# A change to a kernel

A Trainium2 kernel in Tile. Each change is traced through the code before it is run; then its result is given, and at the end why.

## The inputs

From the reference program:

~~~python
D_MODEL = 1024
BATCH = 1
SEQ = 1024
DEPTH = 1
N_META = 16
HGRN_HEAD_V = 128
HGRN_WIDTH = D_MODEL // 2
HGRN_HEADS = HGRN_WIDTH // HGRN_HEAD_V
HGRN_EXPAND = 128
HGRN_KDIM = HGRN_HEADS * HGRN_EXPAND
CHUNK = 64
POOL_WINDOWS = (2, 4, 8, 16)
POOL_GROUPS = len(POOL_WINDOWS)
POOL_WIDTH = D_MODEL // 2
POOL_GROUP_DIM = POOL_WIDTH // POOL_GROUPS
D_FF = 2816
CONV_WIDTH = 3
EPS = 1e-6
LOG_FLOOR = 1e-30
SPLITS = (HGRN_KDIM, HGRN_KDIM, HGRN_WIDTH, HGRN_WIDTH, POOL_WIDTH, D_MODEL, D_MODEL)
IN_COLS = sum(SPLITS)
kernel_name = "hybrid_hgrn2_pool_convffn_trunk"
_drawn_inputs = setup_inputs
def setup_inputs(seed: int = 0) -> dict:
    key = jax.random.key(seed)
    ks = jax.random.split(key, 24)
    nrm = lambda k, shape, s: jax.random.normal(k, shape, jnp.float32) * s
    gain = lambda k, shape: 1.0 + nrm(k, shape, 0.05)
    return {
        "x": nrm(ks[0], (BATCH, SEQ, D_MODEL), 1.0),
        "meta_tokens": nrm(ks[1], (N_META, D_MODEL), 1.0),
        "mix_norm_pre": gain(ks[2], (DEPTH, D_MODEL)),
        "mix_norm_post": gain(ks[3], (DEPTH, D_MODEL)),
        "w_in": nrm(ks[4], (DEPTH, D_MODEL, IN_COLS), D_MODEL ** -0.5),
        "hgrn_lower_bounds": nrm(ks[5], (DEPTH, HGRN_KDIM), 0.5),
        "hgrn_out_norm": gain(ks[6], (DEPTH, HGRN_WIDTH)),
        "w_branch_hgrn": nrm(ks[7], (DEPTH, HGRN_WIDTH, D_MODEL), HGRN_WIDTH ** -0.5),
        "pool_proj": nrm(ks[8], (DEPTH, POOL_GROUPS, POOL_GROUP_DIM, POOL_GROUP_DIM), POOL_GROUP_DIM ** -0.5),
        "pool_scale": gain(ks[9], (DEPTH, POOL_WIDTH)),
        "w_branch_pool": nrm(ks[10], (DEPTH, POOL_WIDTH, D_MODEL), POOL_WIDTH ** -0.5),
        "w_out": nrm(ks[11], (DEPTH, D_MODEL, D_MODEL), D_MODEL ** -0.5),
        "ffn_norm_pre": gain(ks[12], (DEPTH, D_MODEL)),
        "ffn_norm_post": gain(ks[13], (DEPTH, D_MODEL)),
        "ffn_w_gate": nrm(ks[14], (DEPTH, D_MODEL, D_FF), D_MODEL ** -0.5),
        "ffn_w_up": nrm(ks[15], (DEPTH, D_MODEL, D_FF), D_MODEL ** -0.5),
        "ffn_conv_w": nrm(ks[16], (DEPTH, CONV_WIDTH, D_FF), CONV_WIDTH ** -0.5),
        "ffn_conv_b": nrm(ks[17], (DEPTH, D_FF), 0.02),
        "ffn_w_down": nrm(ks[18], (DEPTH, D_FF, D_MODEL), D_FF ** -0.5),
    }
def setup_inputs(seed=0):
    import zlib
    import numpy as np
    out = dict(_drawn_inputs(seed))
    spreads = {}
    factors = {'ffn_conv_b': 4.908}
    for name, (base, spread) in spreads.items():
        noise = np.random.default_rng([zlib.crc32(name.encode()), seed]).standard_normal(out[name].shape)
        drawn = base * np.exp(spread * noise) if base else spread * noise
        out[name] = __import__('jax').numpy.asarray(drawn.astype(out[name].dtype))
    for name, factor in factors.items():
        out[name] = (out[name] * factor).astype(out[name].dtype)
    return out
~~~

## The kernel

This version passes the check below. Parts that the changes do not touch are left out, as marked.

~~~python
from contextlib import ExitStack, nullcontext
import concourse.bass as bass
import concourse.tile as tile
from concourse import mybir
from concourse.masks import make_identity
from concourse._compat import with_exitstack
F32 = mybir.dt.float32
F32R = mybir.dt.float32r
U8 = mybir.dt.uint8
AF = mybir.ActivationFunctionType
ALU = mybir.AluOpType
P = 128
D = 1024
SEQ = 1024
NM = 16
L = SEQ + NM
KD = D // P
HALO = 2
T0 = NM - HALO
TQ = L - T0
CW = TQ // 3
TILES = ((0, 1), (2, 3, 4), (5, 6, 7))
KS = (range(8), range(7, -1, -1), range(8))
LAST = 2
LATE_ON_POOL = tuple(HALO + i * P for i in (4, 5, 6))
SEAM = (("W", "W", "W", "W", "W", "W", "0.take", "1.take 0.add W 0.square m.join 0.norm 1.add 1.square 1.norm"),
        ("", "0.feat | W 1.load", "W 1.feat m.joined m.take", "W m.add m.square", "W m.norm", "W", "m.feat 2.take 2.add", "2.square 3.take 2.norm 3.add", "W 3.square 4.take 3.norm 4.add 4.square 4.norm"),
        ("2.load", "W 2.feat", "W", "3.feat W quarters", "4.feat W 4.sums 4.t2 4.neg", "W 4.t1 4.b22",
         "5.take 4.d3 5.add 4.t3", "5.square 6.take 5.norm 6.add 4.t4", ""))
SEAM4 = ("6.square 5.feat 7.take 6.norm 7.add", "7.square 5.sums 7.norm", "6.feat 5.t2 5.neg 6.sums", "", "7.feat 6.t2 6.neg 7.sums", "7.t2 5.t1 6.t1", "", "7.neg 7.t1 5.b22", "6.b22 5.d3 6.d3 7.b22", "5.t3 7.d3 6.t3 7.t3 5.t4 6.t4 7.t4")
HEADS = 4
NCH = 8
FF = 2816
KF = FF // P
POOL_WINDOWS = (2, 4, 8, 16)
EPS = 1e-6
LOG_FLOOR = 1e-30
KT = 6
HT = 514
HN = HT - HALO
HP = 528
HO = 16 - HALO
EARLY = 4
BEGUN_GATES = 6
SUMS_AT = {5: (2,), 6: (2, 1), 8: (3,), 9: (1,), 11: (4,), 13: (3,), 14: (1,), 15: (4,), 16: (0,), 17: (0,)}
FM_SLOTS = 26
LP = 1088
U0 = LP - L
NRAW = 3
ZA = 4
# ... lines 51 to 57 stand in the diff
CH_Q = [(0, CW), (CW, CW), (2 * CW, CW)]
class Traced:
    def __init__(self, engine):
        self.engine, self.last = engine, None
    def __getattr__(self, name):
        method = getattr(self.engine, name)
        if not callable(method) or name == "dma_start":
            return method
        def issue(*a, **k):
            self.last = method(*a, **k)
            return self.last
        return issue
@with_exitstack
def trunk_kernel(ctx: ExitStack, tc: tile.TileContext, x, meta_tokens, mix_norm_pre,
                 mix_norm_post, w_in, hgrn_lower_bounds, hgrn_out_norm, w_branch_hgrn,
                 pool_proj, pool_scale, w_branch_pool, w_out, ffn_norm_pre, ffn_norm_post,
                 ffn_w_gate, ffn_w_up, ffn_conv_w, ffn_conv_b, ffn_w_down, out):
    nc = tc.nc
    act, dve, pool_e, pe = Traced(nc.scalar), Traced(nc.vector), nc.gpsimd, nc.tensor
    cnt = [0]
    const = ctx.enter_context(tc.tile_pool(name="const", bufs=1))
    upool = ctx.enter_context(tc.tile_pool(name="upool", bufs=2))
    wst = ctx.enter_context(tc.tile_pool(name="wst", bufs=3))
    PSUM = bass.MemoryType.PSUM
    stage = {}
    def open_pool(key, bufs, space=bass.MemoryType.SB):
        stage[key] = ExitStack()
        cnt[0] += 1
        stage[key, "p"] = stage[key].enter_context(
            tc.tile_pool(name=f"{key}{cnt[0]}", bufs=bufs, space=space, reuse_waits="tile"))
    def close_pool(*keys):
        for key in keys:
            stage[key].close()
    dram = ctx.enter_context(tc.tile_pool(name="dram", bufs=1, space=bass.MemoryType.DRAM))
    def nm(s):
        cnt[0] += 1
        return f"{s}_{cnt[0]}"
    def slot(n, dtype=F32, name="s"):
        return stage["fm", "p"].tile([P, n], dtype, tag="fm", name=nm(name), padded_shape=[P, LP])
    def ubig(dtype, name, n=KD * LP):
        return upool.tile([P, n], dtype, tag="u", name=nm(name), padded_shape=[P, KD * LP])
    def bank(name="ps"):
        return stage["ps", "p"].tile([P, 512], F32, tag="ps", name=nm(name))
    def pair(name):
        return stage["pf", "p"].tile([P, 1024], F32, tag="pf", name=nm(name))
    def pair_banks(name="pt"):
        t = pair(name)
        return t[:, :512], t[:, 512:]
    def wraw_tile():
        return wst.tile([P, 1024], F32, tag="wraw", name=nm("wraw"), bufs=NRAW)
    def small(shape, name, tag, bufs=4):
        return sm.tile(shape, F32, tag=tag, name=nm(name), bufs=bufs)
    def rr(a):
        return a.bitcast(F32)
    open_pool("fm", FM_SLOTS)
    stage["sm"] = ExitStack()
    sm = stage["sm"].enter_context(tc.tile_pool(name="sm", bufs=4))
    open_pool("ps", 8, PSUM)
    grow = slot(P, name="grow")
    nc.scalar.dma_start(grow[:KD], mix_norm_pre.rearrange("o (k p) -> (o k) p", p=P) if len(mix_norm_pre.shape) == 2
                        else mix_norm_pre.rearrange("(k p) -> k p", p=P))
    eps_t = const.tile([P, 1], F32, name="eps_t")
    dve.memset(eps_t, EPS)
    act.activation(small([P, 1], "std", "ns"), eps_t, AF.Sqrt)
    ident = const.tile([P, P], F32, name="ident")
# ... lines 123 to 140 left out
        raw = wst.tile([P, n_k * n_c], F32, tag="wraw", name=nm("wraw"), bufs=NRAW, padded_shape=[P, 1024])
# ... lines 142 to 158 left out
    class Loader:
        def __init__(self, srcs, get=wsplit, first=None):
            self.srcs, self.get, self.got, self.at = srcs, get, [], 0
            self.ahead(first)
        def ahead(self, n=None):
            while len(self.got) < min(len(self.srcs), self.at + (n or AHEAD)):
                self.got += self.get(*self.srcs[len(self.got)])
        def next(self):
            self.at += 1
            return self.got[self.at - 1]
# ... lines 169 to 179 left out
    def proj_parts(w, col, n_k, xs, chunks, ws=None, name="pj", by_bank=0, cuts=(), ks=None):
# ... lines 181 to 184 left out
        for at, k in enumerate(ks or range(n_k - by_bank)):
# ... lines 186 to 198 left out
    class Strassen:
# ... lines 200 to 212 left out
        def ahead(self, n):
            while len(self.got) < min(len(self.seq), self.at + n):
                i = len(self.got)
                if i % 2 == 0 and i // 2 < len(self.kept):
                    parts_, tags = self.kept[i // 2]
                    both = [wst.tile([P, 1024], F32R, tag=t, name=nm(t), bufs=NRAW if t == "wraw" else 3) for t in tags]
                    for t, src in zip(both, parts_):
                        self.loaded = nc.sync.dma_start(rr(t), src)
                    for j in range(2):
                        self.got.append([t[:, j * 512 : j * 512 + 512].rearrange("p (k c) -> p k c", k=4) for t in both])
# ... lines 223 to 231 left out
                self.got.append((hi, lo))
# ... lines 233 to 238 left out
        def load_unit(self, u):
# ... lines 240 to 243 left out
            for h in range(2):
# ... lines 245 to 247 left out
                ab.append(v)
# ... lines 249 to 258 left out
        def operand(self, u, p):
            if (u, "first") in self.raws and p in ("P1", "P2"):
                return self.raws[u, "first"][p == "P2"]
            if p in ("P1", "P2", "P4"):
                return self.raws[u, "raw"][("P1", "P2", "P4").index(p)]
            return self.sums[u][("P5", "P6", "P7", "P3").index(p)]
# ... lines 265 to 308 left out
        def rest(self, u, between=None, load=None):
            def then(p):
                for f in (between or {}).get(p, ()):
# ... lines 312 to 330 left out
        def finish(self, at=0):
# ... lines 332 to 339 left out
    class Gates:
# ... lines 341 to 344 left out
        def __init__(self, units, run, early, quarters, base, halo, put):
# ... lines 346 to 354 left out
            self.when, self.ends = {"P6": [], "P5": []}, []
# ... lines 356 to 366 left out
        def load_unit(self, u):
# ... lines 368 to 371 left out
            for h in range(2):
# ... lines 373 to 375 left out
                ab.append(v)
            self.raws[u, "raw"] = ab[0][:, :, :P], ab[0][:, :, P:], ab[1][:, :, :P], ab[1][:, :, P:]
        def operand(self, u, p, hi, lo):
            if (u, "first") in self.raws and p in ("P1", "P2"):
                src = self.raws[u, "first"][p == "P2"]
            else:
# ... lines 382 to 391 left out
                src = {"P1": a11, "P2": a12, "P4": a22, "P7": a21}.get(p)
# ... lines 393 to 396 left out
        def ahead(self, n):
            while len(self.got) < min(len(self.seq), self.step + n):
# ... lines 399 to 405 left out
                self.got.append((hi, lo))
        def product(self, u, p, onto=None):
            assert self.seq[self.step] == (u, p)
            x = pair(p) if onto is None else onto
            self.step += 1
            whi, wlo = self.got[self.step - 1]
            q = self.MOVING[p]
            c0, o0, n = self.span(u, p) if p != "P7" else (0, self.inner(u), HN)
            cuts = [(c0, o0, 512 - o0), (c0 + 512 - o0, 512, n - 512 + o0)][: 1 + (n + o0 > 512)]
            go = dict(skip_group_check=onto is not None)
            for k in range(4):
                xh, xl = (self.bq[q + h][k * len(self.bq[q + h]) // 4] for h in "hl")
                kk = k % xh.shape[1]
                xh, xl = xh[:, kk, :], xl[:, kk, :]
                for c, o, w in cuts:
                    d = x[:, o : o + w]
                    pe.matmul(d, whi[:, k, :], xh[:, c : c + w], start=(k == 0 and onto is None), stop=False, **go)
                    pe.matmul(d, whi[:, k, :], xl[:, c : c + w], start=False, stop=False, **go)
                for c, o, w in cuts:
                    pe.matmul(x[:, o : o + w], wlo[:, k, :], xh[:, c : c + w], start=False, stop=(k == 3), **go)
            return x
        def span(self, u, p="P1"):
            if p in self.SECOND:
                return 0, 0, HN
            n = self.halo(u)
            return self.base - n, (512 - HN // 2 - n if n else 0), n + HN
        def inner(self, u):
            return 512 - HN // 2 if self.halo(u) else 0
        def at(self, u, x, p="P1"):
            if p == "P7":
                return x[:, self.inner(u) : self.inner(u) + HN]
            _, o, n = self.span(u, p)
            return x[:, o : o + n]
        def out(self, u, i, h):
            n = HN if h else HN + self.halo(u)
            if self.units_kind(u) == "V":
                if (u, i) not in self.outs:
                    self.outs[u, i] = slot(NM + L, name="vz")
                t0 = NM + (HF if h else 0)
                return self.outs[u, i][:, t0 : t0 + n]
            if (u, "h", h) not in self.outs:
                self.outs[u, "h", h] = slot(2 * HP, name="go")
            return self.outs[u, "h", h][:, i * HP : i * HP + n]
        def share(self, e, i, n, name):
            if (e, name) not in self.shared:
                self.shared[e, name] = slot(2 * HP, name=name)
            return self.shared[e, name][:, i * HP : i * HP + n]
        def begin(self, e):
            xs = []
            n = [self.span(e + i)[2] for i in range(2)]
            for i in range(2):
                xs.append(self.product(e + i, "P1"))
                self.p1s[e + i] = self.share(e // 2, i, n[i], "p1")
                act.copy(self.p1s[e + i], self.at(e + i, xs[i]))
                self.ahead(self.lead)
                yield
            for i in range(2):
                u = e + i
                self.product(u, "P2", xs[i])
                self.outs[u, "c11"] = self.share(e // 2, i, n[i], "c11")
                self.put(u, 0, 0, self.at(u, xs[i]), None, self.outs[u, "c11"])
                self.ahead(self.lead)
                yield
        def rest(self, u, load=None):
            begun = u < self.early
            x = None
            def end(p=None):
                if u == self.run[-1] and p == "P6":
                    load_ahl()
                self.then()
                self.ahead(self.lead)
                if self.when.get(p):
                    self.when[p].pop(0)()
                self.background()
            if not begun:
                c11 = self.out(u, 0, 0)
                x = self.product(u, "P1")
                act.copy(c11, self.at(u, x))
                end()
                y = self.product(u, "P2")
                self.put(u, 0, 0, c11, self.at(u, y), c11)
                end()
            x = self.product(u, "P6", x)
            c12, c22 = self.out(u, 0, 1), self.out(u, 1, 1)
            n = self.halo(u)
            xo = self.at(u, x)[:, n:]
            if begun:
                p1 = self.p1s[u]
                dve.tensor_tensor(c12, p1[:, n:], xo, ALU.add)
            else:
                act.copy(c12, xo)
            end("P6")
            z = self.product(u, "P5")
            if begun:
                dve.tensor_tensor(c22, p1[:, n:], self.at(u, z, "P5"), ALU.add)
            else:
                act.copy(c22, self.at(u, z, "P5"))
            end("P5")
            self.product(u, "P7", x)
            self.put(u, 1, 1, c22, self.at(u, x, "P7"), c22)
            end()
            self.product(u, "P3", z)
            self.put(u, 0, 1, c12, self.at(u, z, "P3"), c12)
            if load is not None:
                self.load_unit(load)
            end()
            self.product(u, "P4", x)
            c21 = self.out(u, 1, 0)
            if begun:
                self.put(u, 1, 0, p1, self.at(u, x), c21)
            else:
                self.put(u, 1, 0, self.at(u, x), None, c21)
            end()
    def halves_tmp(n):
        t = slot(8 * n, name=nm("tt"))
        return [t[:, i * 4 * n : (i + 1) * 4 * n].rearrange("p (k t) -> p k t", k=4) for i in range(2)]
    def parts(q, d, bq):
        n = 4 // len(bq[q])
        return [(slice(i * n, (i + 1) * n), t[:, :, d]) for i, t in enumerate(bq[q])]
    def put(q, src, d, eng, bq=None):
        for (ks, hi), (_, lo) in zip(parts(q + "h", d, bq or fq), parts(q + "l", d, bq or fq)):
            act.copy(hi, src[:, ks])
            eng.tensor_tensor(lo, src[:, ks], rr(hi), ALU.subtract)
    def row_rstd(ssq, rows, tag):
        std = small([P, 1], "std", tag + "s")
        act.activation(std[:rows], ssq[:rows], AF.Sqrt, bias=eps_t[:rows], scale=1.0 / D)
        rstd = small([P, 1], "rstd", tag + "r")
        dve.reciprocal(rstd[:rows], std[:rows])
        return rstd
    def norm_steps(row, rows, gbc):
        ssq = small([P, 1], "ssq", "nq")
        un = slot(D, name="un")
        act.activation(un[:rows], row[:rows], AF.Square, accum_out=ssq[:rows])
        rstd = row_rstd(ssq, rows, "n")
        yield un
        for j in range(2):
            n = slice(j * 512, (j + 1) * 512)
            dve.scalar_tensor_tensor(un[:rows, n], row[:rows, n], rstd[:rows], gbc[:rows, n], ALU.mult, ALU.mult)
            yield un
# ... lines 545 to 567 left out
    row_tiles = [(0, NM)] + [(NM + P * i, P) for i in range(NCH)]
    def load_row(t0, rows):
        row = slot(D, name="row")
        src = meta_tokens[:, :] if t0 == 0 else x[0, t0 - NM : t0 - NM + rows, :]
        loaded_row.append(nc.sync.dma_start(row[:rows], src))
# ... lines 573 to 581 left out
    rows_in.append(load_row(*vtiles[1]))
# ... lines 583 to 587 left out
    NPR = 4 * KF + 3 * HEADS
    for at, n, src in ((0, 3 * KF, ffn_conv_w[0].rearrange("j (f p) -> (j f) p", p=P)),
                       (3 * KF, KF, ffn_conv_b[0].rearrange("(f p) -> f p", p=P)),
                       (4 * KF, HEADS, hgrn_lower_bounds[0].rearrange("(h p) -> h p", p=P)),
                       (4 * KF + HEADS, HEADS, hgrn_out_norm[0].rearrange("(h p) -> h p", p=P)),
                       (4 * KF + 2 * HEADS, HEADS, pool_scale[0].rearrange("(h p) -> h p", p=P))):
# ... lines 594 to 597 left out
    lbt, ong, psc = (par[:, 4 * KF + i * HEADS : 4 * KF + (i + 1) * HEADS] for i in range(3))
    lb = const.tile([P, HEADS], F32, name="lb")
    oml = const.tile([P, HEADS], F32, name="oml")
    def params():
# ... lines 602 to 604 left out
        gam = const.tile([P, HEADS], F32, name="gam")
        gsum = const.tile([P, HEADS], F32, name="gsum")
# ... lines 607 to 618 left out
    def split_wi(raw):
# ... lines 620 to 625 left out
        wi.append((hi, lo))
# ... lines 627 to 665 left out
    vd = dram.tile([NCH, P, 512], F32, name="vscr")
# ... lines 667 to 671 left out
    SB = 32
    masks = {}
    mbase = const.tile([P, SB], U8, name="mbase")
# ... lines 675 to 678 left out
    pool_e.affine_select(out=mtmp, in_=mtmp, compare_op=ALU.is_ge, fill=0.0, base=0,
                         pattern=[[-2, P // 2], [0, 2]], channel_multiplier=1)
    pool_e.affine_select(out=mtmp, in_=mtmp, compare_op=ALU.is_ge, fill=0.0, base=0,
                         pattern=[[2, P // 2], [1, 2]], channel_multiplier=-1)
    for w in (P // 2, SB):
        pool_e.tensor_tensor(mtmp[:, :w], mtmp[:, :w], mtmp[:, w : 2 * w], ALU.add)
    pool_e.tensor_copy(mbase, mtmp[:, :SB])
    for i, h in enumerate(l for l in LEVELS if l < SB):
        mt = mtmps[:, P + i * P // 2 : P + (i + 1) * P // 2]
        pool_e.memset(mt, 1.0)
        pool_e.affine_select(out=mt, in_=mt, compare_op=ALU.is_ge, fill=0.0, base=0,
                             pattern=[[-2 * h, P // (2 * h)], [0, h]], channel_multiplier=1)
        pool_e.affine_select(out=mt, in_=mt, compare_op=ALU.is_ge, fill=0.0, base=h - 1,
                             pattern=[[2 * h, P // (2 * h)], [0, h]], channel_multiplier=-1)
        for w in (SB, SB // 2):
            pool_e.tensor_tensor(mt[:, :w], mt[:, :w], mt[:, w : 2 * w], ALU.add)
        masks[h] = const.tile([P, SB // 2], U8, name=f"mask{h}")
        pool_e.tensor_copy(masks[h], mt[:, : SB // 2])
    HF = NM + HN
    M0 = 2 * NM
    def V(c, h):
        return heads[h]["v"][:, c * P : (c + 1) * P]
    def blocks(t, lo, h):
        return t[:, lo : NM + L].rearrange("p (b two h) -> p b two h", two=2, h=h)
    heads = [dict() for _ in range(HEADS)]
    fdr, kdr = (dram.tile([HEADS, P, NM + L], F32, name=n) for n in ("fscr", "kscr"))
    kbdr = dram.tile([HEADS, P, SEQ], F32, name="kbscr")
    qdr = dram.tile([HEADS, P, TQ], F32, name="qscr")
    sgd, od, old = (dram.tile([HEADS, P, TQ], F32, name=n) for n in ("gscr", "oscr", "olscr"))
    def put_f(m, half, g):
        n = HN if half else HF
        both = slot(2 * HP, name="fk")
        f, k = both[:, :n], both[:, HP : HP + n]
        act.activation(f, g, AF.Sigmoid)
        act.activation(k, g, AF.Sigmoid, scale=-1.0)
        act.activation(f, f, AF.Identity, bias=lb[:, m : m + 1], scale=oml[:, m : m + 1])
        act.activation(k, k, AF.Copy, scale=oml[:, m : m + 1])
        t0 = NM + (HF if half else 0)
        f2, k2 = (t[:, n - HN :].rearrange("p (b two) -> p b two", two=2) for t in (f, k))
        kb = g[:, n - HN :]
        b2 = kb.rearrange("p (b two) -> p b two", two=2)
        def one():
            dve.tensor_scalar(f, f, LOG_FLOOR, None, ALU.max)
            act.copy(b2[:, :, 0], k2[:, :, 0])
            for t, d in ((f, fdr), (k, kdr)):
                nc.sync.dma_start(d[m][:, t0 : t0 + n], t)
                if not half:
                    nc.sync.dma_start(d[m][:, :NM], t[:, :NM])
        def two():
            dve.reciprocal(b2[:, :, 1], f2[:, :, 1])
            dve.tensor_tensor(b2[:, :, 1], b2[:, :, 1], k2[:, :, 1], ALU.mult)
            nc.sync.dma_start(kbdr[m][:, half * HN : half * HN + HN], kb)
        gates.later(one, two)
    def head_load(h):
        t = heads[h]
        for n_ in ("q", "kb", "f", "k"):
            t[n_] = slot(NM + L, name=n_)
        nc.sync.dma_start(t["f"], fdr[h])
        nc.sync.dma_start(t["q"][:, NM + T0 :], qdr[h])
        nc.sync.dma_start(t["kb"][:, M0:], kbdr[h])
        nc.sync.dma_start(t["k"], kdr[h])
    def head_steps(h):
        t = heads[h]
        f, k, kb, q = (t.pop(n_) for n_ in ("f", "k", "kb", "q"))
        q2, f2 = (t_[:, M0:].rearrange("p (b two) -> p b two", two=2) for t_ in (q, f))
# ... lines 744 to 750 stand in the diff
        yield
        def grow(lv):
            lo = 0 if lv < NM else M0
            kc, fc, qc, fq_ = blocks(k, lo, lv), blocks(f, lo, lv), blocks(q, M0, lv), blocks(f, M0, lv)
            n, nq = (NM + L - lo) // (2 * lv), SEQ // (2 * lv)
            dve.tensor_tensor(kc[:, :, 0, :], kc[:, :, 0, :], fc[:, :, 1, :1].to_broadcast([P, n, lv]), ALU.mult)
            if lv == 1:
                dve.tensor_tensor(q2, q2, fq_[:, :, 0, :].to_broadcast([P, nq, 2]), ALU.mult)
            else:
                dve.tensor_tensor(qc[:, :, 1, :], qc[:, :, 1, :], fq_[:, :, 0, :1].to_broadcast([P, nq, lv]), ALU.mult)
            dve.tensor_tensor(fc[:, :, 0, :1], fc[:, :, 0, :1], fc[:, :, 1, :1], ALU.mult)
        def level_mm(lv):
            ps = bank("sl")
            for c in range(NCH):
                t0 = M0 + c * P
                if lv >= SB:
                    for i in range(P // (2 * lv)):
                        s_, n = t0 + 2 * lv * i, 2 * lv * i
                        pe.matmul(ps[n : n + lv, c * lv : (c + 1) * lv], k[:, s_ : s_ + lv], q[:, s_ + lv : s_ + 2 * lv],
                                  start=True, stop=True)
                    continue
                for n in range(0, P, SB):
                    own = slice(t0 + n, t0 + n + SB)
                    rhs = q[:, own].rearrange("p (b two h) -> p b two h", two=2, h=lv)[:, :, 1, :]
                    pe.matmul(ps[n : n + SB, c * SB // 2 : (c + 1) * SB // 2], k[:, own], rhs, start=True, stop=True)
            return ps
        def level_out(lv, ps):
            if lv >= SB:
                o3 = sc.rearrange("p (c t) -> p c t", c=NCH)
                p3 = ps[:, : NCH * lv].rearrange("p (c h) -> p c h", c=NCH)
                for i in range(P // (2 * lv)):
                    n = 2 * lv * i
                    act.copy(o3[n : n + lv, :, n + lv : n + 2 * lv], p3[n : n + lv])
                return
            o4 = near.rearrange("p (c b two h) -> p c b two h", c=NCH, two=2, h=lv)[:, :, :, 1, :]
            p4 = ps[:, : NCH * SB // 2].rearrange("p (c b h) -> p c b h", c=NCH, h=lv)
            nb = SB // (2 * lv)
            m4 = masks[lv].rearrange("p (o b h) -> p o b h", o=1, h=lv).to_broadcast([P, NCH, nb, lv])
            dve.copy_predicated(o4, m4, p4)
        ps = bank("sb")
        for c in range(NCH):
            for n in range(0, P, SB):
                own = slice(M0 + c * P + n, M0 + c * P + n + SB)
                pe.matmul(ps[n : n + SB, c * SB : (c + 1) * SB], kb[:, own], q[:, own], start=True, stop=True)
        grow(1)
# ... lines 796 to 803 stand in the diff
                                  vd[:, :, h * P : (h + 1) * P].rearrange("c p v -> p c v"))
        for lv in LEVELS:
            ps = level_mm(lv)
            if lv == NM:
                for i in range(HALO):
                    pe.matmul(ps[:NM, 256 + i : 257 + i], k[:, i * NM : (i + 1) * NM],
                              q[:, NM + T0 + i : NM + T0 + i + 1], start=True, stop=True)
                act.copy(scm, ps[:NM, 256 : 256 + HALO])
            if lv == SB:
                pe.transpose(ps[:NM, 384:512], k[:, NM:M0], ident)
                pe.matmul(ps[:, 320 : 320 + HALO], vmeta, scm, start=True, stop=True)
                act.copy(ktm, ps[:NM, 384:512])
                act.copy(om, ps[:, 320 : 320 + HALO])
            grow(lv)
            level_out(lv, ps)
            if lv == SB // 2:
                for n in range(0, P, SB):
                    act.copy(sc.rearrange("p (c t) -> p c t", c=NCH)[n : n + SB, :, n : n + SB], n3[n : n + SB])
            yield
        kt = slot(NCH * P, name="kt")
        for j in range(2):
            pt = bank("pt")
            for i in range(4):
                t0 = M0 + (4 * j + i) * P
                pe.transpose(pt[:, i * P : (i + 1) * P], k[:, t0 : t0 + P], ident)
            act.copy(kt[:, j * 512 : (j + 1) * 512], pt)
            yield
        st = slot(NCH * P, name="st")
        for j in range(2):
            ps = bank("ds")
            if j == 0:
                pe.matmul(ps[:, :P], ktm, vmeta, start=True, stop=True)
            cs = range(3) if j == 0 else range(3, NCH - 1)
            for c in cs:
                i = (c + 1) % 4
                pe.matmul(ps[:, i * P : (i + 1) * P], kt[:, c * P : (c + 1) * P], V(c, h), start=True, stop=True)
            if j == 0:
                act.copy(st[:, :P], ps[:, :P])
            for c in cs:
                i, t0 = (c + 1) % 4, M0 + c * P
                dve.scalar_tensor_tensor(st[:, (c + 1) * P : (c + 2) * P], st[:, c * P : (c + 1) * P],
                                         f[:, t0 : t0 + 1], ps[:, i * P : (i + 1) * P], ALU.mult, ALU.add)
            yield
        o = slot(TQ, name="o")
        act.copy(o[:, :HALO], om)
        for j in range(2):
            ps = bank("po")
            for i in range(4):
                c = 4 * j + i
                t0 = M0 + c * P
                pe.matmul(ps[:, i * P : (i + 1) * P], V(c, h), sc[:, c * P : (c + 1) * P], start=True, stop=False)
                pe.matmul(ps[:, i * P : (i + 1) * P], st[:, c * P : (c + 1) * P], q[:, t0 : t0 + P],
                          start=False, stop=True)
            act.copy(o[:, HALO + j * 512 : HALO + (j + 1) * 512], ps)
            if j == 0:
                yield
        t.clear()
        sg = slot(TQ, name="sg")
        nc.sync.dma_start(sg, sgd[h])
        rs = slot(TQ, name="rs")
        act.activation(rs, o, AF.Square)
        rh, rl = split(rs, "r")
        dve.scalar_tensor_tensor(o, o, ong[:, h : h + 1], sg, ALU.mult, ALU.mult)
        yield
        for lo, n in CH_Q:
# ... lines 869 to 874 left out
        def ln():
            with tc.issue_after(act.last.ins):
                act.activation(rs, rs, AF.Ln, bias=eps_t)
            gates.when["P5"].append(exp)
# ... lines 879 to 885 left out
        def fin():
            ahl[h] = split(o, "a")
            if h >= HEADS - KEEP_HEADS:
# ... lines 889 to 891 left out
        gates.when["P6"].append(ln)
    def load_ahl():
        for h in range(HEADS - KEEP_HEADS):
# ... lines 895 to 898 left out
    phi, plo = [None] * HEADS, [None] * HEADS
    def post_v(g, vz):
# ... lines 901 to 903 left out
        def one():
            cur.append(slot(L, name="s1"))
# ... lines 906 to 926 left out
    def post_pp(g, pp):
        a, b_ = (uhi_f[:, (2 * g + i) * LP : (2 * g + i) * LP + TQ] for i in range(2))
# ... lines 929 to 938 left out
    def ghalo(u):
        return NM if GUNITS[u][0] in "FV" else HALO
# ... lines 941 to 943 left out
        at = slice(n, n + HN) if h else slice(0, n)
# ... lines 945 to 974 left out
    def job(kind, i):
# ... lines 976 to 979 left out
        if kind == "BA":
            return (wblock(w_branch_hgrn[0], 0, HEADS, i * P, P), HEADS, a_x, CH_Q, lambda r: post_branch(sas, i, r))
        return (wblock(w_branch_pool[0], 0, HEADS, i * P, P), HEADS, p_x, CH_Q, lambda r: post_branch(sbs, i, r))
# ... lines 983 to 986 left out
    def keep(*what, lo=None):
        tiles_ = [wst.tile([P, 1024], F32R, tag="whi", name=nm("whi"))]
        tiles_.append(wst.tile([P, 1024], F32R, tag="wlo", name=nm("wlo")) if lo is None else lo)
        at = [KEPT.index(key) for key, _ in what]
        with behind():
            for i, (_, src) in enumerate(what):
# ... lines 993 to 999 left out
        for h, t in enumerate(tiles_):
            if len(at) == 2 and at[1] == at[0] + 1 and at[0] % 2 == 0:
                owed.append((kept[at[0] // 2][h], rr(t)))
                continue
            for i, n in enumerate(at):
                c = (n % 2) * 512
                owed.append((kept[n // 2][h][:, c : c + 512], rr(t)[:, i * 512 : (i + 1) * 512]))
    owed = []
    def pay():
        while owed:
            nc.sync.dma_start(*owed.pop(0))
    def keep_first(u):
        raw = wst.tile([P, 1024], F32R, tag="wraw", name=nm("wraw"), bufs=NRAW)
# ... lines 1013 to 1016 left out
    def keep_unit(u, w):
        ab = []
        for h in range(2):
            t = wraw_tile().rearrange("p (k c) -> p k c", k=4)
            nc.sync.dma_start(t, wblock(w, 4 * h, 4, 0, 2 * P))
            ab.append(t)
# ... lines 1023 to 1044 left out
    def halo_sums(bq, d):
# ... lines 1046 to 1049 left out
        t4 = small([P, 4 * n], "t4", f"t4{n}", 1).rearrange("p (k t) -> p k t", k=4)
# ... lines 1051 to 1091 left out
    with tc.manual_schedule(engines={E.Activation, E.DVE, E.PE}):
# ... lines 1093 to 1095 left out
        gcol = small([P, KD], "gcol", "gcol")
        wi += [tuple(wst.tile([P, 1024], F32R, tag=t, name=nm(t)) for t in ("whi", "wlo")) for _ in range(3)]
        wi.append((slot(1024, F32R, "wihi"), slot(1024, F32R, "wilo")))
# ... lines 1099 to 1103 left out
        def sq(i):
            ssq = small([P, 1], "ssq", "nq")
# ... lines 1106 to 1171 left out
        mm_(0, 4, 5)
        hi_(1, 4, 5)
        lo_(1, 4, 5)
        hi_(0, 6, 7)
        wi_hi(3)
        mm_(1, 4, 5)
        lo_(0, 6, 7)
        wi_lo(3)
        hi_(1, 6, 7)
        lo_(1, 6, 7)
        mm_(0, 6, 7)
        mm_(1, 6, 7)
        v_norm(2)
        v_norm(3)
        for i in range(2):
            v_feat(2 + i)
            v_norm(4 + i)
        for i in range(2):
            v_out(vb[i], vtiles[i][0])
        for i in range(2, len(vtiles)):
            ps = bank("pv")
            for k in range(KD):
                v_mm(ps, vtiles[i][0], k)
            if i < 5:
                v_feat(i + 2)
            if i == 5:
                v_feat(7)
                v_feat(8)
            v_norm(i + 4)
            if i == 3:
                params()
            if i == 5:
                for q in ("t2", "t3", "t4"):
                    two_halves(gq, q, NM)
                sums = [gate_steps(d) for d in ds]
            if i == len(vtiles) - 1:
                with tc.issue_after(loaded_row[-1].ins):
                    gates.load_first(0)
                    gates.load_first(1)
                gates.ahead(2)
            for j in SUMS_AT.get(i, ()):
                next(sums[j], None)
            v_out(ps, vtiles[i][0])
        gates.load_first(2)
        gates.ahead(4)
        close_pool("ps")
        open_pool("pf", 3, PSUM)
        open_pool("ps", 2, PSUM)
        gates.load_first(3)
        at = 8
        for e in range(0, BEGUN_GATES, 2):
            p = gates.begin(e)
            for n in range(4):
                if n < 2 and e + 2 < BEGUN_GATES and e + 2 + n > 3:
                    gates.load_first(e + 2 + n)
                if n == 0 and e + 2 >= BEGUN_GATES:
                    gates.load_unit(GRUN[0])
                next(p)
                at += 1
                if at == 10:
                    dve.tensor_tensor(vm_hl[:NM], vm_hl[:NM], vm_low[:NM], ALU.add)
                    nc.sync.dma_start(vmd, vm_hl[:NM])
                for j in SUMS_AT.get(at, ()):
                    next(sums[j], None)
            next(p, None)
# ... lines 1237 to 1255 stand in the diff
        gates.load_unit(GRUN[1])
        for i, u in enumerate(GRUN):
            gates.rest(u, *GRUN[i + 2 : i + 3])
        gates.background(99)
        assert len(ahl) == HEADS and all(next(g_, 0) == 0 for g_ in gens) and len(gens) == HEADS
    close_pool("ps", "pf")
    open_pool("ps", 8, PSUM)
    jobs_ = [(k, i) for k, i in order if k[0].isupper()]
    branch = [o_ for o_ in jobs_ if o_[0] in ("BA", "BB")]
    loads_ = []
    for o_ in jobs_:
        n = branch.index(o_) if o_ in branch else 0
        loads_.append(tuple(job(*p_)[0] for p_ in branch[n - n % 2 : n - n % 2 + 2]) if o_ in branch else job(*o_)[:1])
    def wsplit_pp(src):
        (hi, lo), = wsplit(src, HEADS, P)
        return [(hi[:, g : g + 1], lo[:, g : g + 1]) for g in range(HEADS)]
    loader = Loader(loads_, lambda *a: wsplit_pp(*a) if len(a) == 1 else wsplit2(*a), first=1)
    def split_z(c, k):
        n = len(TILES[c]) * P
        a = HALO + TILES[c][0] * P
        zc = slot(2 * n + (2 * HALO if c == 0 else 0), F32R, "zc")
        zh, zl = zc[:, :n], zc[:, n : 2 * n]
        act.copy(zh, z[k][:, a : a + n])
        dve.tensor_tensor(zl, z[k][:, a : a + n], rr(zh), ALU.subtract)
        if c == 0:
            zm = zc[:, 2 * n :]
            act.copy(zm[:, :HALO], z[k][:, :HALO])
            dve.tensor_tensor(zm[:, HALO:], z[k][:, :HALO], rr(zm[:, :HALO]), ALU.subtract)
            return zh, zl, zm
        return zh, zl
    z0 = []
    with tc.manual_schedule(engines={E.PE}):
        for kind, i in order:
            if kind == "w":
                keep_first(i) if i < EARLY else next(keeps[i - EARLY])
                continue
            src, n_k, xs, chunks, post = job(kind, i)
            if kind in ("BA", "BB"):
                at = branch.index((kind, i))
                for b_, m in branch[at : at + 2] if at == 0 else branch[at + 1 : at + 2]:
                    load_gate(sas if b_ == "BA" else sbs, b_ == "BB", m)
            ws = loader.next()
            if (kind, i) == ("BB", KD - 1):
                z0 = [split_z(0, k) for k in range(ZA)]
            banks = proj(None, 0, n_k, xs, chunks, ws=ws, name="p" + kind.lower(),
                         by_bank=2 if (kind, i) == ("BB", KD - 1) else 0,
                         ks=(2, 3, 0, 1) if kind == "BA" else None)
            loader.ahead()
            pay()
            post(banks)
            mark()
            if kind == "BB":
                dve.tensor_tensor(sas[i], sas[i], sbs[i], ALU.add)
                z[i] = sas[i]
    urgent.clear()
    if TRUNC:
        close_pool("ps", "sm", "fm")
        return
    hs = dram.tile([TQ, D], F32, name="hscr")
    close_pool("ps")
    open_pool("pf", 4, PSUM)
    fq, v1 = {}, None
    for name, names in (("v1", ("b11h", "b11l", "b21h", "b21l")), ("v2", ("b22h", "b22l", "t1h", "t1l"))):
        n, o = (HP, HO) if name == "v1" else (HN, 0)
        t = ubig(F32R, name)[:, : 16 * n].rearrange("p (i k t) -> p i k t", i=4, k=4)
        v1 = v1 or t
        fq.update({q: [t[:, i, :, o : o + (HT if o else HN)]] for i, q in enumerate(names)})
    def add_quarters(*names):
        for q in names:
            two_halves(fq, q, HALO)
        halo_sums(fq, slice(0, HALO))
# ... lines 1327 to 1342 left out
    class Mixer:
        def __init__(self):
            self.uses, self.loads, held = [], [], []
            for c in range(3):
                for k in KS[c]:
                    if k not in held:
                        self.loads.append((c, k))
                        held = (held + [k])[-AHEAD:]
                    self.uses.append(max(i for i, l in enumerate(self.loads) if l[1] == k))
# ... lines 1352 to 1354 left out
        def ahead(self):
            while len(self.got) < len(self.loads):
                if len({j for j in self.uses[self.at :] if j < len(self.got)}) == AHEAD:
                    break
                self.got.append(wo_load(*self.loads[len(self.got)]))
# ... lines 1360 to 1363 left out
        def next(self):
            self.at += 1
            return self.parts[self.uses[self.at - 1]]
    wo = Mixer()
    def load_res(t0):
        row = slot(D, name="row2")
        if t0 == 0:
            nc.sync.dma_start(row[:HALO], meta_tokens[T0:NM, :])
        else:
            nc.sync.dma_start(row, x[0, t0 - HALO : t0 - HALO + P, :])
        return row
    def t_tmp(n, name):
        return slot(n, name=nm(name))
    def to_quarters(un, t_at, n, pt, eng):
# ... lines 1378 to 1389 left out
        d = slice(s_.start + HALO, s_.stop + HALO)
# ... lines 1391 to 1420 left out
    def mix_meta(at, w, x_):
        zm = z_at[at][2]
        for j in range(2):
            n = slice(j * 512, (j + 1) * 512)
            for m, w_ in ((2 * HALO, w[0]), (HALO, w[1]))[:: -1 if at else 1]:
                pe.matmul(x_[:m, n], zm[:, :m], w_[:, n], start=(at == 0 and m > HALO), stop=(at == KD - 1),
                          skip_group_check=True)
    class Row:
        def __init__(self, t0, n, x_):
            self.t0, self.n, self.x, self.todo = t0, n, x_, {}
        def join(self):
            both, self.low = slot(D, name="pmh"), slot(D, name="pml")
            act.copy(both[: 2 * HALO], self.x[: 2 * HALO])
            nc.sync.dma_start(self.low[:HALO], both[HALO : 2 * HALO])
            self.x = both
        def joined(self):
            dve.tensor_tensor(self.x[:HALO], self.x[:HALO], self.low[:HALO], ALU.add)
        def take(self):
            n = self.n
            self.m, self.ssq = slot(D, name="m1"), small([P, 1], "ssq2", "mq", 6)
# ... lines 1441 to 1443 left out
        def root(self, n, tag):
            self.std = small([P, 1], "std", tag + "s")
            act.activation(self.std[:n], self.ssq[:n], AF.Sqrt, bias=eps_t[:n], scale=1.0 / D)
        def scale(self, n, tag):
            rstd = small([P, 1], "rstd", tag + "r")
# ... lines 1449 to 1455 left out
        def square(self):
            n, self.ssq, self.un = self.n, small([P, 1], "ssq", "nq"), slot(D, name="un")
# ... lines 1458 to 1464 left out
    def load_rows(*tiles):
        rows.update({t0: load_res(t0) for t0 in (HALO + i * P if i is not None else 0 for i in tiles)})
# ... lines 1467 to 1482 left out
    def sum_w(k):
# ... lines 1484 to 1487 left out
        for n, (d, src) in enumerate(((0, up_[:, 1]), (1, dn[:, 1]), (3, wsum[k][:, 0]), (2, wsum[k][:, 3]))):
            later.append((tick[0] + (1, 1, 2, 3)[n], wsum[k][:, d], src))
# ... lines 1490 to 1540 left out
    ffn = Strassen([((ffn_w_up if up else ffn_w_gate)[0], 2 * j * P) for j, up in UNITS], RUN, EARLY, fq,
                   HALO, lambda u: 0 if UNITS[u][1] else HALO, put_ffn, whole_ffn)
# ... lines 1543 to 1571 left out
    def prep(s_, k):
        if not big:
            big.append(ubig(F32, "acc", 8 * SEQ).rearrange("p (k c) -> p k c", k=8))
            big.append(ubig(F32R, "rot", 8 * SEQ).rearrange("p (k c) -> p k c", k=8))
# ... lines 1576 to 1582 left out
    z_at.update(enumerate(z0))
# ... lines 1584 to 1588 left out
    def begin(c):
        for i in TILES[c]:
            R[i] = Row(HALO + i * P, P, pair("pm"))
    def step(c, at, *first):
        w = wo.next()
# ... lines 1594 to 1614 left out
    with tc.manual_schedule(engines={E.PE, E.Activation, E.DVE, E.Pool}):
        for i in ("m", 0, 1):
            R[i] = Row(0 if i == "m" else HALO + i * P, HALO if i == "m" else P, pair("pm"))
        for c in range(3):
# ... lines 1619 to 1625 left out
            for j in range(LAST):
                ws.append(wo.next())
                next_z(1)
            for n_, i in enumerate(TILES[c]):
                for j in range(LAST):
                    mix_tile(c, KD - LAST + j, ws[j], R[i].x, i - TILES[c][0])
                if n_ + 1 == len(TILES[c]):
# ... lines 1633 to 1638 left out
                elif c == 2 and n_ == 1:
                    ffn.ahead(4)
                run(*SEAM[c][KD - LAST + n_].split())
# ... lines 1642 to 1667 left out
    ssq4 = const.tile([P, 2, NCH], F32, name="ssq4")
    NT = NCH // 2
# ... lines 1670 to 1673 left out
    def multiply(banks, ops, first, last, tiles=range(NT)):
# ... lines 1675 to 1686 left out
        held[k] = (hi[:, :512], lo[:, :512]), (hi[:, 512:], lo[:, 512:])
    items = [(s_, k) for s_ in range(3) for k in range(KH)]
    held = {}
# ... lines 1690 to 1696 left out
    def load_h(t):
        hrow[t] = slot(D, name="hrow")
        nc.sync.dma_start(hrow[t], hs[HALO + t * P : HALO + (t + 1) * P, :])
# ... lines 1700 to 1704 left out
    def finish(t, left, right):
        std = small([P, 1], "std", "fstd")
        act.activation(std, ssq4[:, 0, t : t + 1], AF.Sqrt, bias=ssq4[:, 1, t : t + 1], scale=1.0 / D)
        rstd = small([P, 1], "rstd", "frstd")
        dve.reciprocal(rstd, std)
        row = hrow[t]
        for j, src in enumerate((left, right)):
# ... lines 1712 to 1759 left out
    for n, k in enumerate(range(KT, KH)):
# ... lines 1761 to 1777 left out
    sums4 = small([P, 1], "sums4", "mq", 6)
    with tc.manual_schedule(engines={E.Activation, E.DVE}):
        for t in range(NT):
            left = lefts[t % 2]
            for i, (ps, n) in enumerate(pieces if t == NT - 1 else ((banks[t], slice(0, 512)),)):
# ... lines 1783 to 1800 left out
def kernel(**inputs):
# ... lines 1802 to 1808 left out
    for name in _INS:
        a = _np.ascontiguousarray(inputs[name])
        arrays[f"in_{name}_dram"] = a
        args.append(nc.dram_tensor(f"in_{name}_dram", a.shape, _mybir.dt.from_np(a.dtype), kind="ExternalInput").ap())
    for i, (shape, dtype) in enumerate(_OUTS):
        dt = _mybir.dt.from_np(_np.dtype(dtype))
        args.append(nc.dram_tensor(f"out_{i}_dram", shape, dt, kind="ExternalOutput").ap())
# ... lines 1816 to 1820 left out
~~~

## The check

Each version is built for the chip and then run in the instruction-level simulator with its race detector on. The run must end, and the outputs must be finite and agree with the reference within bounds. A version can fail by a data race, a semaphore race, a deadlock, NaN or inf, wrong values, a read of memory that it has not written, or a refusal by the build. The simulator fills memory that was never written with NaN and refuses most reads of bytes that still belong to an earlier tile. Tile gives a tile its slot at its first write; tiles of one tag take their slots in the order in which the code first writes them, while other ready work may be reordered; a deadlock over slots is found when the kernel is built. The race detector takes semaphore waits and drains, with what follows from them, as order. Queue order serves between TensorE's matmuls and transposes, except in the row-tile case below; on another engine it does not order a compute instruction's write after an earlier compute instruction's read, whatever the distance. It also counts as data races, when nothing orders them, two engines on one PSUM bank and 32-partition quadrant, reads included; two matmuls from different row tiles of one tiling mode into one bank and quadrant; and two Pool instructions in which different Q7 cores both read or both write the same 16 partitions, the cores being counted from each operand's start partition. A wait on an engine's compute instruction covers its earlier compute instructions. Most reads of SBUF or PSUM bytes last written under another tensor's name are refused, padding included.

## Change 1, to the kernel above

~~~diff
--- before.py
+++ after.py
@@ -51,7 +51,7 @@
 AHEAD = 3
 ORDER = ("BA0 w0 BA1 w1 BA2 w2 BA3 w3 PP0 PP1 PP2 PP3 BA4 w4 BA5 w4 BA6 w4 BA7 BB0 w5 BB1 w5 BB2 w5 BB3 w5 "
          "BB4 BB5 BB6 BB7")
-HSTART, HLOAD, HPERIOD, HSTEPS = 19, 12, 15, 14
+HSTART, HLOAD, HPERIOD, HSTEPS = 19, 22, 30, 14
 KEEP_HEADS = 2
 TRUNC = False
 CH_ALL = [(0, 348), (348, 346), (694, 346)]
@@ -744,7 +744,8 @@
         dve.tensor_tensor(q2[:, :, 1], q2[:, :, 1], f2[:, :, 1], ALU.mult)
         pool_e.memset(f[:, NM - 1 : NM], 1.0)
         pool_e.memset(k[:, NM - 1 : NM], 0.0)
-        sc, near = slot(NCH * P, name="sc"), small([P, NCH * SB], "near", "near", 1)
+        sc_, near = slot(LP, name="sc"), small([P, NCH * SB], "near", "near", 2)
+        sc = sc_[:, : NCH * P]
         n3 = near.rearrange("p (c t) -> p c t", c=NCH)
         pool_e.memset(near, 0.0)
         pool_e.memset(sc, 0.0)
@@ -796,8 +797,8 @@
         dve.copy_predicated(n3, mbase.rearrange("p (o t) -> p o t", o=1).to_broadcast([P, NCH, SB]),
                             ps[:, : NCH * SB].rearrange("p (c t) -> p c t", c=NCH))
         yield
-        scm, vmeta, ktm, om = (small(sh, n_, n_, 1) for n_, sh in
-                               (("scm", [NM, HALO]), ("vmeta", [NM, P]), ("ktm", [NM, P]), ("om", [P, HALO])))
+        vmeta, ktm = (small([NM, P], n_, n_, 2) for n_ in ("vmeta", "ktm"))
+        scm, om = (sc_[:n_, NCH * P + i * HALO : NCH * P + (i + 1) * HALO] for i, n_ in enumerate((NM, P)))
         v = t["v"] = slot(NCH * P, name="vh")
         nc.sync.dma_start(vmeta, vmd[:, h * P : (h + 1) * P])
         nc.sync.dma_start(v.rearrange("p (c v) -> p c v", c=NCH),
@@ -1237,19 +1238,24 @@
     hs_ = [-HSTART]
     def head_slot():
         n, hs_[0] = hs_[0], hs_[0] + 1
-        h, i = divmod(n - 4, HPERIOD)
+        p, i = divmod(n - 4, HPERIOD)
         if n == 0:
             head_load(0)
+            head_load(1)
         if n < 4:
             return
-        if h < HEADS and i < HSTEPS:
-            if i == 0:
-                gens.append(head_steps(h))
-            next(gens[h])
-            if i == HLOAD and h + 1 < HEADS:
-                head_load(h + 1)
-        if 0 < h <= HEADS and i < 2:
-            next(gens[h - 1], None)
+        if 0 < p <= 2 and i < 4:
+            next(gens[2 * p - 2 + i % 2], None)
+        if i % 2:
+            return
+        i //= 2
+        if p < 2 and i < HSTEPS:
+            for h in (2 * p, 2 * p + 1):
+                if i == 0:
+                    gens.append(head_steps(h))
+                next(gens[h])
+            if p == 0 and i in (HLOAD // 2, HLOAD // 2 + 1):
+                head_load(2 + i - HLOAD // 2)
     gens = []
     gates.then = head_slot
     with tc.manual_schedule(engines={E.PE}):
~~~

### Trace

1. The diff, hunk by hunk.
- Hunk 1: `HLOAD` 12 to 22, `HPERIOD` 15 to 30; `HSTART` 19 and `HSTEPS` 14 stay.
- Hunk 2: `sc` becomes columns 0:1024 of an `fm` tile `sc_` of `LP` = 1088 columns; tag `near` in pool `sm` goes from 1 to 2 slots.
- Hunk 3: tags `vmeta` and `ktm` go to 2 slots; `scm` [16, 2] and `om` [128, 2] become views of `sc_`.
- Hunk 4: `head_slot` runs heads in pairs (0,1), (2,3), loads two heads at n = 0, and loads heads 2 and 3 during the first pair. It touches the `fm` tag (`FM_SLOTS` = 26) and the `ps` tag (2 banks).

2. Indices of the new views. `scm` is columns 1024:1026 on partitions 0:16 and `om` is columns 1026:1028; both lie inside 1088 and clear of `sc`. `pool_e.memset(sc, 0.0)` stops at column 1024, so is either view read unwritten? `act.copy(scm, ps[:NM, 256 : 256 + HALO])` at lv = 16 precedes the matmul at lv = 32 that reads it, given `LEVELS` ascending (its line is left out). `act.copy(om, ...)` precedes `act.copy(o[:, :HALO], om)`. Both are fp32 SBUF operands from partition 0, legal for ScalarE and as a moving operand.

3. SBUF. `near` adds 1024 bytes per partition, `vmeta` and `ktm` 512 each; the two small tags go away. Net growth is about 2 KiB; the total cannot be formed, since several tiles are left out. The slot size of `fm` stays 1088 × 4 = 4352 bytes.

4. Number of steps in `head_steps`. Yields: 1 before `grow`, 1 after the `sb` bank, 7 levels (1 to 64), 2 for `kt`, 2 for `st`, 1 in the `o` loop, 1 after `split(rs, "r")`: 15. Against `HSTEPS` = 14: the old code makes 14 plain `next` calls and two `next(..., None)` calls, so call 15 reaches yield 15 and call 16 ends the generator. The count agrees.

5. The new schedule by hand. n = 0 loads heads 0 and 1. Pair 0 steps at n = 4, 6, ..., 30 (14 steps each); heads 2 and 3 load at n = 26 and 28. At n = 34 to 37 the tail calls go to heads 0, 1, 0, 1. Pair 1 steps at n = 34, ..., 60, with tail calls at n = 64 (head 2), 65 (head 3), 66, 67. The old schedule ended with head 3 at n = 64 and 65, so two more calls of `head_slot` are needed.

6. Are there enough calls? `rest` calls `end` 5 times for a begun unit and 7 otherwise. `GRUN` is left out. The columns of `w_in` other than the values are q, f, g, pool (512 each) and two gates (1024 each), 4096 in all, and `load_unit` slices two blocks of P columns, which gives 16 units of 256. With 6 begun: 30 + 70 = 100 calls, n from -19 to 80. If `GRUN` starts with the begun units, unit 13 covers n = 60 to 66, unit 14 covers 67 to 73, unit 15 covers 74 to 80. Call 67 exists.

7. The deferred ends. Head 2 finishes at n = 66 (P4 of unit 13) and head 3 at n = 67 (P1 of unit 14), so two `ln` wait in `when["P6"]`, which pops one per P6: head 2 at n = 69, head 3 at n = 76. Each `exp` follows at the next P5, n = 70 and 77; three further `end` calls and `gates.background(99)` remain for `fin`. `load_ahl()` runs at n = 76 and covers heads 0 and 1, whose `ln` run at the P6 ends n = 41 and 48. The assertion `len(ahl) == HEADS` can hold, on the inferred unit count.

8. Reads of DRAM scratch moved earlier. `head_load(1)` moves from n = 16 to n = 0, head 2 from 31 to 26, head 3 from 46 to 28. Are `fdr`, `kdr`, `kbdr`, `qdr` written by then? A unit holds two row blocks, so heads 0 and 1 come from one pair of units; if `GRUN` starts with the begun units, `HSTART` = 19 falls at the last product of the fourth begun unit. `then()` runs before `background()`, and `put_f` defers its stores through `gates.later(one, two)`, so the second block's stores may lag by a call or two. The order of `GUNITS` and the body of `later` are left out. This stays open as an unwritten read.

9. PSUM. Every bank that the printed steps take (`sb`, `sl`, `pt`, `ds`, `po`) is emptied before that step's yield, so two heads alternate through 2 banks without one holding a bank across the other's step. At n = 34 head 0's tail and both new heads' first steps take no `ps` bank until `act.copy(o[:, HALO + j * 512 ...], ps)` has read it. No cycle over banks shows.

10. Small tags. `near` of head 2 (step 1, n = 34) reuses head 0's slot, last read at lv = 16. `vmeta` and `ktm` of head 2 come at step 3, after head 0's last read in the `st` loop at step 12. Two slots serve two live heads.

11. Slots of `fm`. One head holds q, kb, f, k from its load; kb is last read at step 2; `sc_` and v join; `kt` at step 10, with k last read at step 11; `st` at 12; f and `kt` die at 13; o at 14.
- n = 26 (step 12): q, f, `sc_`, v, `kt`, `st` = 6 per head, 12, plus 4 of head 2 = 16.
- n = 28 (step 13): 12 at the start, 8 at the end, plus 4, plus 4 of head 3 = 16.
- n = 30 to 33: q, `sc_`, v, `st`, o = 5 per head, 10 + 8 = 18.
- n = 34 and 35: head 0 turns to o, sg, rs and the two parts of `split`, while heads 2 and 3 add `sc_`: 5 + 5 + 10 = 20.
- n = 38: heads 2 and 3 hold q, f, k, `sc_`, v = 10, heads 0 and 1 hold o and rs until `fin`, 14 at least.

12. The same count for the old schedule: at step 13, 4 + 4; at step 14, 5 + 4 = 9; at the handover 5 + 5 = 10, with later at most two kept `ahl` pairs. The new peak is 20, about ten more, which leaves 6 of 26 for everything else.

13. What else is live? n = 32 to 38 is unit 9, not begun: `out` holds two `go` tiles or two `vz` tiles, with `fk`, `s1` and finished outputs waiting on deferred stores. `two_halves(gq, q, NM)` makes t2, t3, t4 in high and low form, read by every unit to the end; a quarter of up to [P, 4, 528] in fp32 is up to 8448 bytes, two slots, so six quarters would take 12 slots if they come from `slot`. Those lines are left out. Even a smaller remainder exceeds 6. The releasing readers (head 1's tail, `ln`, the P6 products) are written later, with TensorE under `manual_schedule`, and first writes keep code order, so a 27th tile waits on work queued behind it.

14. Weighing. Views, banks and small tags close. The unwritten read of step 8 is possible but would be met only in the simulator. The slot count of steps 11 to 13 rests on printed lifetimes and would be met at the build: 20 head tiles of 26 near n = 34, against 10 before. The forecast is a deadlock over `fm` slots.

Verdict before the run: it deadlocks (chance of passing: 27 in 100).

### Result

The version deadlocked.

~~~text
DeadlockException: Deadlock detected!
Tile wraw_350_3281 (needed by I-3282, InstDMACopy from kernel.py::375) is waiting for a slot of tag 'wraw' of pool 'wst' (bufs=3); all of that tag's slots are held by wraw_314_3005, wraw_315_3007, wraw_349_3279.
Tile rs_358_3314 (needed by I-3315, InstActivation from kernel.py::67) is waiting for a slot of tag 'fm' of pool 'fm1' (bufs=26); all of that tag's slots are held by f_333_3146, f_345_3225, k_334_3147, k_346_3226, kb_332_3145, kb_344_3224, o_339_3199, o_341_3211, q_331_3144, q_343_3223, rh_354_3297, rl_355_3298, rs_353_3295, sg_357_3312, t2h_110_657, t2h_111_658, t2l_112_659, t2l_113_660, t3h_114_661, t3h_115_662, t3l_116_663, t3l_117_664, t4h_118_665, t4h_119_666, t4l_120_667, t4l_121_668.
If the tiles on a line above must be live at the same time, raise bufs= for their tag or give some of them another tag.
  line 1822, in kernel: with _tile.TileContext(nc, schedule_with_timeline_sim=True) as tc:
~~~

## Trying a fix

Steps 11 to 13 found it. Of tag `fm`'s 26 slots, twelve hold `t2h_110` to `t4l_121`, eight heads 2 and 3's loads, six `o_339`, `o_341`, `rs_353`, `rh_354`, `rl_355`, `sg_357`; head 1's `rs_358` waits. Those loads must follow both tails.

~~~diff
--- before.py
+++ after.py
@@ -52,5 +52,5 @@
 ORDER = ("BA0 w0 BA1 w1 BA2 w2 BA3 w3 PP0 PP1 PP2 PP3 BA4 w4 BA5 w4 BA6 w4 BA7 BB0 w5 BB1 w5 BB2 w5 BB3 w5 "
          "BB4 BB5 BB6 BB7")
-HSTART, HLOAD, HPERIOD, HSTEPS = 19, 22, 30, 14
+HSTART, HLOAD, HPERIOD, HSTEPS = 19, 34, 36, 14
 KEEP_HEADS = 2
 TRUNC = False
@@ -475,5 +475,5 @@
                 self.then()
                 self.ahead(self.lead)
-                if self.when.get(p):
+                for _ in self.when.get(p, ())[:]:
                     self.when[p].pop(0)()
                 self.background()
@@ -1245,6 +1245,6 @@
         if n < 4:
             return
-        if 0 < p <= 2 and i < 4:
-            next(gens[2 * p - 2 + i % 2], None)
+        if p < 2 and 2 * HSTEPS <= i < 2 * HSTEPS + 4:
+            next(gens[2 * p + i % 2], None)
         if i % 2:
             return
@@ -1255,6 +1255,7 @@
                     gens.append(head_steps(h))
                 next(gens[h])
-            if p == 0 and i in (HLOAD // 2, HLOAD // 2 + 1):
-                head_load(2 + i - HLOAD // 2)
+        if p == 0 and i == HLOAD // 2:
+            head_load(2)
+            head_load(3)
     gens = []
     gates.then = head_slot
~~~

Eight slots leave the tight spot: tails run at n = 32 to 35, loads at 38, the second pair from 40 to 66, its tails at 68 to 71, within the 80 calls inferred. Running all waiting `ln` at one P6 lets heads 2 and 3, which both end after the P6 at n = 69, run theirs at the last one, n = 76. The risk is the second pair's middle: twelve head tiles and twelve quarters leave two slots for a unit's outputs, so another deadlock over `fm` is quite possible. Chance of passing: 57 in 100.

The patched version passed the check.

The pass confirms that removing heads 2 and 3's eight tiles from the first pair's 14th step (n = 30) closes the deadlock; it was not run on a chip. The patch leaves `wraw` at 3 slots, so the message's line on `wraw_350` was no separate fault. It cures the fault but gives up loading them during the first pair. "must follow both tails" is too strong: with only one head loaded, 12 + 4 + 4 + 5 = 25 fits. "the 80 calls" should be 100, ending at n = 80, on the unit count that step 6 infers, since `GRUN` is left out. The `when` loop and later second pair are not proven alone.

## Why change 1 failed

The rule comes from the message: every live tile of a tag holds one of its slots, and a first write waits when all are held. A deadlock follows when every release depends in turn on that write. By the printed code `o_341` and `sg_357` cannot be released before `rs_358` is written, because the `Square` into `rs` must read `o` before the product with `sg` overwrites it. The other releases are written later still, likely behind TensorE work under `manual_schedule` that needs later `fm` tiles. The original kernel ran these lines one head at a time, with one head loaded ahead: 12 + 4 + 5 = 21.

On a chip. The build stops while the instructions are being ordered, so no program exists and nothing reaches a chip.

The trace in hindsight. Steps 11 to 13 decided it; the 12 quarter slots, guessed from left-out lines, are confirmed. The timing ran one step late.
- Step 4, "7 levels", "15": `grow(1)` precedes the loop, and `o_339`, `o_341` precede `q_343`, giving 6 levels and 14 printed yields.
- Steps 5 and 7: the P6 ends of heads 2 and 3 stay 69 and 76.
- Step 11, "o at 14": 13; sg and rs come at n = 30, not 34. Likewise `kt` comes at step 9, k is last read at 10, `st` comes at 11, and f and `kt` die at 12.
- Step 9 puts the last copy into o at n = 34; it is n = 30.
- Step 10 puts head 0's last read of `vmeta` and `ktm` at step 12; it is step 11.
- Step 12 carries the same late steps, and its "new peak is 20" does not occur: head 0's sg is already freed at n = 30.
- Step 13 counts `go`, `vz`, `fk`, `s1`; the message lists none.
- Step 14, "20 head tiles ... near n = 34": 14 held, at n = 30.

Step 8: `head_load(1)` at n = 0 passes in the patched version; loads at 26 and 28 were not run.

To carry over. When a change runs two generators at once or loads the next ones earlier under one shared tag, count the live tiles call by call, including tiles that stay for the whole phase, against `bufs`. Fix the number of yields first, since it sets which tiles overlap. A count above `bufs` is only a wait unless the releases themselves depend on the waiting write.
